# A change to a kernel

A Trainium2 kernel in raw Bass. Each change is traced through the code before it is run; then its result is given, and at the end why.

## The inputs

From the reference program:

~~~python
D_MODEL = 2048
BATCH = 1
SEQ = 256
DEPTH = 1
HEAD_DIM = 64
Q_BLOCK = 128
A_GROUPS = ((128, 1), (512, 4), (2048, 16))
A_HEADS_PER_GROUP = 4
A_HEADS = A_HEADS_PER_GROUP * len(A_GROUPS)
B_HEADS = 8
B_KV_HEADS = 2
B_WINDOW = 128
C_HEADS = 12
C_KV_HEADS = 2
CMP_BLOCK = 32
CMP_STRIDE = 16
CMP_HIDDEN = 256
SLC_BLOCK = 64
SLC_TOPK = 16
C_WINDOW = 512
N_BRANCHES = 3
D_FF = 5632
RMS_EPS = 1e-6
NEG_INF = -1e30
A_OUT = A_HEADS_PER_GROUP * HEAD_DIM
B_OUT = B_HEADS * HEAD_DIM
C_OUT = C_HEADS * HEAD_DIM
A_QKV_COLS = 3 * A_HEADS * HEAD_DIM
B_Q_COLS = B_HEADS * HEAD_DIM
B_KV_COLS = 2 * B_KV_HEADS * HEAD_DIM
C_Q_COLS = C_HEADS * HEAD_DIM
C_KV_COLS = 6 * C_KV_HEADS * HEAD_DIM
C_GATE_COLS = 3 * C_HEADS
GATE_COLS = N_BRANCHES * D_MODEL
IN_COLS = A_QKV_COLS + B_Q_COLS + B_KV_COLS + C_Q_COLS + C_KV_COLS + C_GATE_COLS + GATE_COLS
DEPTH_2 = 2
GRID_W = 64
D_MIX = D_MODEL
N_MIXERS = 4
D_GROUP = D_MIX // N_MIXERS
N_NA_HEADS = D_GROUP // HEAD_DIM
def setup_inputs(seed=0):
    out = dict(first_inputs(seed))
    for name, value in second_inputs(seed + 1).items():
        if name != "x":
            out[name + "_2"] = value
    return out
def setup_inputs(seed=0):
    import zlib
    import numpy as np
    out = dict(_drawn_inputs(seed))
    spreads = {}
    factors = {'qk_gain': 3.149,
     'sinks': 8.0,
     'cmp_pos': 8.0,
     'ffn2_norm': 2.83,
     'norm_g_2': 8.0,
     'b_ada_2': 7.006,
     'na_rel_bias_2': 8.0,
     'conv_b_2': 8.0,
     'conv_ln_g_2': 8.0,
     'conv_ln_b_2': 8.0,
     'final_g_2': 5.523}
    for name, (base, spread) in spreads.items():
        noise = np.random.default_rng([zlib.crc32(name.encode()), seed]).standard_normal(out[name].shape)
        drawn = base * np.exp(spread * noise) if base else spread * noise
        out[name] = __import__('jax').numpy.asarray(drawn.astype(out[name].dtype))
    for name, factor in factors.items():
        out[name] = (out[name] * factor).astype(out[name].dtype)
    return out
~~~

## The kernel

This version passes the check below. Parts that the changes do not touch are left out, as marked.

~~~python
from contextlib import ExitStack
from math import prod
import numpy as np
import concourse.bass as bass
from concourse import mybir
F32 = mybir.dt.float32
F32R = mybir.dt.float32r
ALU = mybir.AluOpType
ACT = mybir.ActivationFunctionType
AXX = mybir.AxisListType.X
P = 128
S = 256
TT = S // P
D = 2048
DC = D // P
FF = 5632
FC = FF // P
DH = 64
EPS = 1e-6
W2 = 2 * P
KC = 4
SLAB = KC * W2
RING = 4
SPLIT_FFN, SPLIT_MIX = 4, 3
WN, WK = 512, 2
DOWN = FC // WK
PARTS = ((0, 6), (6, 11))
ACT_CHUNKS = 4 * max(j1 - j0 for j0, j1 in PARTS)
NCMP, CMP_STRIDE, CMP_END = 15, 16, 31
TAPS = 31
SHIFT = 16
SQUARE = 32
GU_GROUPS, DOWN_GROUPS = FF // WN, D // WN
GU_SLABS = 16 * GU_GROUPS
FFN_SLABS, FFN_GROUPS = GU_SLABS + DOWN * DOWN_GROUPS, GU_GROUPS + len(PARTS) * DOWN_GROUPS
PART_DOWN = [2 * (j1 - j0) for j0, j1 in PARTS]
def part_of(j):
    return next(p for p, (j0, j1) in enumerate(PARTS) if j0 <= j < j1)
def gu_at(j):
    return 16 * j + DOWN_GROUPS * sum(PART_DOWN[:part_of(j)])
# ... lines 41 to 46 left out
PROJ, GATES, BRANCH, OUTG = 18, 24, 24, D // WN
BR_SLABS = 4 + 8 + 16
MIX_SLABS = 4 * PROJ + 1 + 8 + 4 * GATES + BR_SLABS + 8 * OUTG
# ... lines 50 to 52 left out
S_F1, S_MIX = 0, FFN_SLABS
S_F2 = S_MIX + MIX_SLABS
# ... lines 55 to 64 left out
    for first, runs in ((G_F1, ffn), (G_MIX, [-MIX_GROUPS]), (G_F2, ffn), (G_LAY[0], [-LAY_GROUPS]), (G_LAY[1], [-LAY_GROUPS])):
        start = 1 - pairs[-1] if pairs else 0
        for n in runs:
            pairs += [1 - start] * n if n > 0 else [(start + i) % 2 for i in range(-n)]
    return pairs
# ... lines 70 to 83 stand in the diff
    return S_MIX + 4 * p + 2 * min(max(p - CMP_P0, 0), CMP_STEPS)
S_CG = proj_at(PROJ)
S_GATES = S_CG + 1
CGW = DH
NORMED = {1: (0, 2, 0), 2: (2, 2, 0), 3: (4, 2, 0), 4: (6, 2, 1), 5: (8, 2, 1), 6: (10, 2, 1),
# ... lines 89 to 137 left out
    half = DH // 2
# ... lines 139 to 170 left out
AT = 2 * SLAB
SILU = AT + 2 * FC * S
ACTS = ACT_CHUNKS * S
ADA_RING = SILU + 2 * WN
ADA_ACC = ADA_RING + 2 * SLAB
# ... lines 176 to 203 left out
ODD = LT2 + 768
LATE_AT = SILU
UN = max(DIST + MIX_END - BASE_END, ADA_ACC + 2 * WN)
LNX = LPT
# ... lines 208 to 214 stand in the diff
assert RES + TT * D <= LSQ
assert LATE_AT + CONST_COLS - MIX_END <= UN
RAW_GROUPS = 2
XW = S + 2
# ... lines 219 to 223 left out
assert RAW + 2 * DC * XW <= UPAD and RAW + (2 * DC - 4) * XW <= DIAG
# ... lines 225 to 227 left out
    def mark(self, *key):
        key = key[0] if len(key) == 1 else key
        self.n += 1
        self.marks[key] = self.n
        return self.handle, 1
    def after(self, *key):
        key = key[0] if len(key) == 1 else key
        return self.handle, self.marks[key] if self.final else 1
def build(nc, a, out, const, marks, final):
    ctx = ExitStack()
    with ctx:
# ... lines 239 to 242 left out
        def sem(name):
            return ctx.enter_context(nc.semaphore(name))
        def signal(name):
            return Signal(sem(name), marks.setdefault(name, {}), final)
        x = sb("x_res", [P, TT, D])
        hx_at = nc.sbuf_base
        hx = sbr("h_split", [P, 2, DC, S])
        kcs = sb("kcs", [P, 3, NCMP])
        stage = sb("stage", [P, RING, SLAB])
# ... lines 252 to 259 left out
        rstd = sb("rstd", [P, 6, TT])
# ... lines 261 to 273 left out
        arena = sb("arena", [P, arena_pad + SHIFT + 3 * 2 * SLAB + UN])
        arena_at = nc.sbuf_base - (SHIFT + 3 * 2 * SLAB + UN) * 4
        h_plain = nc.alloc_sbuf_tensor_at("h_plain", [P, 2, DC, S], F32, offset=hx_at)
        def over(name, shape, dtype, at):
            return nc.alloc_sbuf_tensor_at(name, shape, dtype, offset=arena_at + 4 * at)
        ws = over("split_slabs", [P, SPLIT_FFN, 2, SLAB], F32R, 0)
        narrow_ws = over("narrow_split_slabs", [P, SPLIT_MIX, 2, SLAB], F32R, SHIFT)
        u_at = SHIFT + 3 * 2 * SLAB
        U = over("U", [P, UN], F32, u_at)
# ... lines 283 to 288 stand in the diff
        raw_last = over("raw_split_last", [P, XW], F32R, u_at + SILU)
        shift_out = sb("shift_out", [P, 2])
        norm_split = over("norm_split", [P, 2, 2, 2 * S], F32R, u_at + LEB)
        osp = over("heads_split", [P, 12, 2, S], F32R, u_at + OSP)
        msp = over("merged_split", [P, 2, DC, S], F32R, u_at + MSP)
        ps = ctx.enter_context(nc.psum_tensor("ps", [P, 8, 512], F32))
        def u(start, *shape):
            v = U[0:shape[0], start:start + prod(shape[1:])]
            if len(shape) == 3:
                v = v.rearrange("p (a b) -> p a b", a=shape[1])
            if len(shape) == 4:
                v = v.rearrange("p (a b c) -> p a b c", a=shape[1], b=shape[2])
            return v
        def cst(name, rows=P):
            lo, hi = CONST[name]
            if hi <= BASE_END:
                return base[0:rows, lo:hi]
            at = DIST + lo - BASE_END if hi <= MIX_END else LATE_AT + lo - MIX_END
            return U[0:rows, at:at + hi - lo]
# ... lines 308 to 314 stand in the diff
        yrs = u(YRS, P, S)
        merged = u(GT, P, 48, S)
        qk, vn = u(QK, P, 25, S), u(VN, P, TT, 9, P)
        oT = u(OT, P, 4, S)
        probs_at = [u(EB, P, EW[0]), u(EB + EW[0], P, EW[1])]
# ... lines 320 to 338 left out
        ident_in, const_in, gain_in, par_in, mix_in, late_in, small_in, final_in, out_done = (sem(n) for n in (
            "ident_in", "const_in", "gain_in", "par_in", "mix_in", "late_in", "small_in", "final_in", "out_done"))
        bias_sp, bias_pool, partner_in = sem("bias_sp"), sem("bias_pool"), sem("partner_in")
        gate_row_in, gate_in = sem("gate_row_in"), sem("gate_in")
        gate_row = nc.dram_tensor("gate_row", (2, D), F32, kind="Internal").ap()
        x_in = [sem(f"x_in{b}") for b in range(4)]
        x_first = sem("x_first")
        slab_in = [sem(f"slab_in{k}") for k in range(RING)]
        ada_in = [sem(f"ada_in{k}") for k in range(2)]
        slab_done = sem("slab_done")
        evacuated = sem("evacuated")
        silu_done = sem("silu_done")
# ... lines 351 to 356 stand in the diff
        joined = signal("raw_parts_joined")
        token_half, x_half, gained = (signal(n) for n in ("token_half", "x_half", "h_gained"))
        h_ready, turned, squared, mean_done, root_done, rstd_ready, scaled, rounded = (signal(n) for n in (
            "h_ready", "x_turned", "squared", "mean_done", "root_done", "rstd_ready", "scaled", "rounded"))
# ... lines 361 to 365 left out
        vec_out = signal("vector_results")
# ... lines 367 to 372 left out
        plain = set()
# ... lines 374 to 405 left out
        def stream():
# ... lines 407 to 437 left out
            for l in range(2):
# ... lines 439 to 446 left out
                for p, q0, q1 in OUT_ORDER:
                    wide_slabs(a["w_out_2"][l], p * WN, q0, q1)
        stream()
        assert len(slabs) == S_END
        loaded, _count = [], [0] * RING
        for n, parts in enumerate(slabs):
            _count[n % RING] += 16 * len(parts)
            loaded.append(_count[n % RING])
        out_slabs = {n for l in range(2) for n in range(S_LAY[l] + LAY_SLABS - 8 * OUTG, S_LAY[l] + LAY_SLABS)}
        in_wide_ring = lambda n: n < S_MIX or S_F2 <= n < S_LAY[0] or n in out_slabs
        stage_starts = (S_F1, S_F2 - 8 * OUTG, S_F2, S_LAY[0] + LAY_SLABS - 8 * OUTG, S_END - 8 * OUTG)
# ... lines 458 to 463 stand in the diff
        by_vector |= {S_LAY[l] + LAY_SLABS - 8 * OUTG + k for l in range(2) for k in (0, 1, 3)}
        nth, nth_pool, nth_vec, slot, before, _user, _k = {}, {}, {}, {}, {}, {}, 0
        last_branch = S_F2 - 8 * OUTG - 1
        for n in range(len(slabs)):
            if n in (S_F1, S_MIX, S_F2, S_LAY[0], min(out_slabs), S_LAY[1] + LAY_SLABS - 8 * OUTG):
# ... lines 469 to 471 left out
            if n in plain:
                continue
            ring_n = SPLIT_FFN if n < S_MIX or S_F2 <= n < S_LAY[0] else SPLIT_MIX
# ... lines 475 to 481 left out
            before[n] = _user.get(slot[n])
            if n >= S_MIX and _k < _new + ring_n:
                before[n] = max(_old.get(slot[n], 0), _old.get(slot[n] + _side, 0))
            if n == S_F2 + 3:
                before[n] = max(before[n], last_branch)
            _user[slot[n]] = _last = n
            _k += 1
        def slab_loaded(n):
            return slab_in[n % RING], loaded[n]
# ... lines 491 to 497 stand in the diff
            return sum(prod(dst.shape[1:]) * dst.shape[0] for dst, _ in slabs[n]) // P
        def acc(g):
            return ps[:, 2 * PAIR[g], :]
        def acc2(g):
            return ps[:, 2 * PAIR[g]:2 * PAIR[g] + 2, :]
        def gate_acc(f):
            return 1 - PAIR[(G_F1, G_F2)[f]]
# ... lines 505 to 614 left out
        def _(sp):
# ... lines 616 to 673 left out
            for l in range(2):
                for n in range(S_LAY[l], S_LAY[l] + LAY_SLABS):
                    load(n)
                    k = n - S_LAY[l] - 6
                    if k == 0:
                        sp.wait_ge(*(h_ready.after("cat", 0, 2) if l else rstd_ready.after(3)))
# ... lines 680 to 689 left out
                    if l == 1 and n == S_LAY[l] + 4 * PIECE + 16:
                        sp.wait_ge(*h_ready.after("cat", 1, 2))
# ... lines 692 to 698 left out
            for k in (2, 3, 4):
                store(k, vec_out.after("res", k))
            sp.wait_ge(out_done, 16 * len(FINAL_PARTS))
        @block.gpsimd
# ... lines 703 to 709 stand in the diff
                m0, m1 = 4 * b, 4 * b + 4
                if (l, b) == (0, 3):
                    m1 = DC - 1
                    nc.gpsimd.tensor_tensor(plain_h[:, m1, :], raw_part(l, 0, m1)[:, 0:S].bitcast(F32), raw_part(l, 1, m1)[:, 0:S].bitcast(F32), ALU.add
                                            ).then_inc(*joined.mark(l, "last"))
                lo_at = raw_views[l][2]
                parts = [raw_views[l][0][:, at + m0 * XW:at + m1 * XW].rearrange("p (c w) -> p c w", c=m1 - m0)[:, :, 0:S].bitcast(F32) for at in (0, lo_at)]
                nc.gpsimd.tensor_tensor(plain_h[:, m0:m1, :], parts[0], parts[1], ALU.add).then_inc(*joined.mark(l, b))
            for n in range(S_END):
                for l in range(2):
                    if n == S_LAY[l] + 2:
                        pool.wait_ge(slab_done, S_LAY[l])
# ... lines 722 to 724 left out
                if n == S_MIX + 8:
                    pool.wait_ge(slab_done, S_MIX)
# ... lines 727 to 730 left out
                if n == S_LAY[0] + MASKED:
                    pool.wait_ge(slab_done, S_LAY[0])
# ... lines 733 to 737 left out
                for l in range(2):
                    if n == S_LAY[l] + MASKED:
                        pool.wait_ge(*gained.after(3 + l, 3, 1))
                        if l == 1:
                            pool.wait_ge(*h_ready.after("cat", 0, 2))
# ... lines 743 to 748 left out
                        for k in range(4):
                            nc.gpsimd.tensor_tensor(nbias[:, 2 * k:2 * k + 2], bias_windows(k), mask, ALU.add).then_inc(*pool_out.mark(l, k))
        @block.tensor
        def _(pe):
# ... lines 753 to 760 left out
            def split_passes(bank, n, moving, first, last, chunks=KC, width=W2, col0=0, outs=2):
# ... lines 762 to 770 left out
                for c in range(outs):
                    for kk in range(chunks):
                        at = col0 + c * P
                        ins = mm(bank[:, c * S:(c + 1) * S], w[1][:, kk, at:at + P], moving(kk, 0),
                                 start=False, stop=last and c == outs - 1 and kk == chunks - 1)
                return ins
            def value_passes(bank, n, k):
# ... lines 778 to 785 left out
                for T in range(TT):
                    for kk in range(KC):
                        ins = mm(bank[:, T * W2:(T + 1) * W2], hx[:, 0, KC * k + kk, T * P:(T + 1) * P], w[1][:, kk, :],
# ... lines 789 to 808 left out
            def head_gates(g, n):
# ... lines 810 to 816 left out
                for kk in range(DC):
                    ins = mm(acc(g)[0:CGW, 0:S], w[1][:, kk, :], hx[:, 0, kk, :], start=False, stop=kk == DC - 1)
# ... lines 819 to 851 left out
            def first_product(g, n, r):
                def passes(k, which, i, first=False, last=False):
                    w = slab_part(n + k, which).rearrange("p (c w) -> p c w", c=KC)
                    for c in range(2):
                        for kk in range(KC):
                            ins = mm(acc(g)[:, c * S:(c + 1) * S], w[:, kk, c * P:(c + 1) * P], hx[:, i, KC * k + kk, :],
                                     start=first and c == 0 and kk == 0, stop=last and c == 1 and kk == KC - 1)
                    return ins
                def high(k):
                    pe.wait_ge(hi_done, nth[n + k])
                    pe.wait_ge(*rounded.after(r, k, 1))
                    passes(k, 0, 0, first=k == 0)
                    pe.wait_ge(*slab_split(n + k))
                    passes(k, 1, 0)
                def low(k):
                    pe.wait_ge(*h_ready.after(r, k))
                    passes(k, 0, 1, last=k == 3).then_inc(slab_done, 1)
# ... lines 869 to 874 left out
            def wide_passes(pair, n, stationary, first, last):
                w = [slab_part(n, i).rearrange("p (c w) -> p c w", c=WK) for i in range(2)]
                pe.wait_ge(hi_done, nth[n])
                for kk in range(WK):
                    for T in range(TT):
                        for i in range(2):
                            mm(ps[:, 2 * pair + T, :], stationary(kk, i)[:, T * P:(T + 1) * P], w[0][:, kk, :],
                               start=first and kk == 0 and i == 0, stop=False)
                pe.wait_ge(*slab_split(n))
                for kk in range(WK):
                    for T in range(TT):
# ... lines 886 to 891 stand in the diff
                    for kk in range(WK):
                        for T in range(TT):
                            ins = mm(ps[:, 2 * pair + T, :], hx[:, k, kk, T * P:(T + 1) * P], w[i][:, kk, :],
                                     start=first and kk == 0, stop=False)
                    return ins
                pe.wait_ge(hi_done, nth[n])
# ... lines 898 to 900 left out
                pe.wait_ge(*h_ready.after(0, 0, "first"))
                sweep(0, 1)
                pe.wait_ge(*slab_split(n))
                sweep(1, 0).then_inc(slab_done, 1)
            def last_passes(pair, n, stationary, r):
                w = [slab_part(n, i).rearrange("p (c w) -> p c w", c=WK) for i in range(2)]
                pe.wait_ge(hi_done, nth[n])
                for T in range(TT):
# ... lines 909 to 911 left out
                    if T == 0:
                        pe.wait_ge(*slab_split(n))
                    for kk in range(WK):
                        ins = mm(ps[:, 2 * pair + T, :], stationary(kk, 0)[:, T * P:(T + 1) * P], w[1][:, kk, :],
                                 start=False, stop=kk == WK - 1)
                    ins.then_inc(*(token_half.mark(r) if T == 0 else (slab_done, 1)))
            def tail_passes(pair, n, stationary, r):
                for T in range(TT):
                    for k in range(TAIL):
                        w = [slab_part(n + k, i).rearrange("p (c w) -> p c w", c=WK) for i in range(2)]
                        if T == 0:
                            pe.wait_ge(hi_done, nth[n + k])
# ... lines 924 to 926 left out
                        if T == 0:
                            pe.wait_ge(*slab_split(n + k))
                        for kk in range(WK):
                            ins = mm(ps[:, 2 * pair + T, :], stationary(k, kk, 0)[:, T * P:(T + 1) * P], w[1][:, kk, :],
                                     start=False, stop=k == TAIL - 1 and kk == WK - 1)
                        if T == 1:
                            ins.then_inc(slab_done, 1)
                        elif k == TAIL - 1:
                            ins.then_inc(*token_half.mark(r))
            def turn_x(r, b):
                if r > 0 and b > 0:
                    pe.wait_ge(*h_ready.after(r, b - 1))
                if r == 0 and b > 1:
                    pe.wait_ge(*h_ready.after(r, b - 2))
# ... lines 941 to 951 left out
            def ada_fold(f):
                pe.wait_ge(const_in, 16)
                pe.wait_ge(ada_summed, ADA_GROUPS * (f + 1))
                mm(ps[:, 4, 0:16 * ADA_GROUPS], fold, ada_sums, start=True, stop=True).then_inc(ada_folded, 1)
            def ffn(f, s0, g0, r):
                def between(i):
                    if i == ADA_AT[-1] + ADA_FOLD:
                        ada_fold(f)
                def gate_and_up(j):
                    for side in range(2):
                        g = g0 + up_group(j)
                        if side == 0 and j not in (PARTS[0][0], PARTS[1][0]):
                            pe.wait_ge(silu_done, GU_GROUPS * f + j)
                        elif g > 0:
                            pe.wait_ge(evacuated, g if side else g - 1)
                        for q in range(8):
                            n = s0 + gu_at(j) + 8 * side + q
                            if (f, j, side, q) == (0, 0, 0, 0):
                                opening_passes(gate_acc(f), n)
# ... lines 971 to 976 stand in the diff
                            if (f, j, side, q) == (0, 0, 1, 5):
                                turn_late_params()
                            if (f, j, side, q) == (1, 0, 0, 1):
                                turn_x(2, 3)
                            between(n - s0)
                def down(part):
                    s1, g1, per, last_j = s0 + down_at(part), g0 + down_group(part), PART_DOWN[part], GU_GROUPS * f + PARTS[part][1]
                    for d in range(DOWN_GROUPS):
                        if d == 0:
                            pe.wait_ge(silu_done, last_j)
# ... lines 987 to 1240 left out
            for l in range(2):
# ... lines 1242 to 1322 left out
                for p, q0, q1 in OUT_ORDER:
                    if q0 == 0:
                        pe.wait_ge(evacuated, g + p - 1)
                    for q in range(q0, q1):
                        if p == 0 and q in (0, 4, 6):
                            pe.wait_ge(*h_ready.after("cat", l, {0: 0, 4: 1, 6: 2}[q]))
# ... lines 1329 to 1342 left out
        def _(act):
            fn = nc.scalar.activation
            def chained(ins, *key):
                ins.then_inc(*act_out.mark(*key))
                act.wait_ge(*act_out.after(*key))
            act.dma_start(base[:, 0:P], const[:, 0:P]).then_inc(ident_in, 16)
            for b in range(4):
                cols = slice(b * WN, (b + 1) * WN)
# ... lines 1351 to 1354 left out
            nc.scalar.preload_act_table_set("silu_and_others")
            cursor = [0]
            def rounded_part(n):
                return fn(slab_part(n, 0, size(n)), stage[:, n % RING, 0:size(n)], ACT.Copy)
# ... lines 1359 to 1365 stand in the diff
                        rounded_part(m).then_inc(hi_done, 1)
                    cursor[0] += 1
            square_n = [0]
            def squares(r, b, tokens=range(TT)):
                if b == 3 and 0 in tokens:
                    nc.scalar.preload_act_table_set("sqrt_and_others")
                for T in tokens:
                    if r > 0 and b == 3 and T == 0:
                        act.wait_ge(*x_half.after(r))
                    elif r > 0:
# ... lines 1376 to 1382 left out
            def rstd_of(r):
                act.wait_ge(*mean_done.after(r))
                fn(root[:, r % 2, :], meansq[:, r % 2, :], ACT.Sqrt, bias=eps, scale=1.0 / D).then_inc(*root_done.mark(r))
# ... lines 1386 to 1399 left out
            def shift_h(r, b, shift):
                act.wait_ge(*scaled.after(r, b))
                act.wait_ge(slab_done, S_LAY[r - 3] + 4 * RAW_GROUPS - 4 + b + 1)
                for c in range(4):
                    m = 4 * b + c
                    last = fn(hx[:, 0, m, :], plain_h[:, m, :], ACT.Identity, bias=shift[:, m:m + 1])
                    if c % 2:
                        last.then_inc(*gained.mark(r, b, c // 2))
            def silu(f, j, s0, r):
                act.wait_ge(slab_done, s0 + gu_at(j) + 8)
                act.wait_ge(*rstd_ready.after(r))
                if f + j > 0:
                    act.wait_ge(act_turned, GU_GROUPS * f + j)
# ... lines 1413 to 1418 stand in the diff
                for k in range(2):
                    fn(ats[:, 0, (at + 2 * k) * S:(at + 2 * k + 2) * S], ps[:, 6 + k, :], ACT.Copy).then_inc(act_hi, 1)
            def late_params():
                act.wait_ge(small_in, SMALL)
                fn(lgt[:, 0, :], logit[:, :, :].rearrange("p a b -> p (a b)"), ACT.Abs).then_inc(*act_out.mark("labs"))
                act.wait_ge(*act_out.after("labs"))
                fn(lgt[:, 1, :], lgt[:, 0, :], ACT.Exp, scale=-1.0).then_inc(*act_out.mark("lexp"))
                act.wait_ge(*vec_out.after("par", 2))
                fn(cact[:, :], pcol("c_2", 0, DC), ACT.Silu).then_inc(*act_out.mark("cact"))
            def ffn_act(f, s0, g0, r):
                def gate_and_up(j):
                    for q in range(16):
                        round_upto(s0 + gu_at(j) + q)
# ... lines 1432 to 1436 left out
                            squares(2, 3)
                        if (f, j, q) == (1, 0, 7):
                            rstd_of(2)
                        if (f, j, q) == (0, 0, 8):
# ... lines 1441 to 1448 stand in the diff
                    per, last = PART_DOWN[part], part == len(PARTS) - 1
                    for i in range(per * DOWN_GROUPS):
                        round_upto(s0 + down_at(part) + i)
                        if i == 8:
                            round_act(f, PARTS[part][1] - 1)
# ... lines 1454 to 1691 left out
        def _(dve):
            v = nc.vector
            def chained(ins, *key):
                ins.then_inc(*vec_out.mark(*key))
                dve.wait_ge(*vec_out.after(*key))
# ... lines 1697 to 1702 left out
                chained(v.tensor_scalar(half, meansq[:, r % 2, :], -0.5 / D, -0.5 * EPS, ALU.mult, ALU.add), "half", r)
# ... lines 1704 to 1708 left out
            def finish(T):
# ... lines 1710 to 1713 left out
                chained(v.tensor_scalar(half, mean_T, -0.5 / D, -0.5 * EPS, ALU.mult, ALU.add), "half", 5, T)
# ... lines 1715 to 1719 left out
                for k, (t, lo, hi) in enumerate(FINAL_PARTS):
                    if t == T and k not in (1, 5):
                        part = u(RES, P, TT, D)[:, T, lo:hi]
# ... lines 1723 to 1733 left out
            def turn_block(r, b, a, ks=range(P // SQUARE)):
                tokens, cols = slice(a * SQUARE, (a + 1) * SQUARE), slice(b * WN, (b + 1) * WN)
# ... lines 1736 to 1739 left out
                for k in ks:
                    part = slice(k * SQUARE, (k + 1) * SQUARE)
# ... lines 1742 to 1764 left out
            def scale_h(l, b):
# ... lines 1766 to 1768 left out
                part, spread = plain_h[:, 4 * b:4 * b + 4, :], ps[:, 5, 0:S].unsqueeze(1).broadcast_to([P, 4, S])
                v.tensor_tensor(part, part, spread, ALU.mult).then_inc(*scaled.mark(3 + l, b))
            def rest_shifted(l, b):
# ... lines 1772 to 1776 left out
                last.then_inc(*h_ready.mark(3 + l, b))
            def norm_mix():
# ... lines 1779 to 1784 left out
                v.tensor_scalar(half_rstd[:, :], rstd[:, 1, :], 0.5, None, ALU.mult).then_inc(*vec_out.mark("half_rstd"))
# ... lines 1786 to 1807 left out
            def slab_lo(n):
                if n in by_vector:
                    dve.wait_ge(hi_done, nth[n])
                    v.tensor_tensor(slab_part(n, 1), stage[:, n % RING, :], slab_part(n, 0).bitcast(F32), ALU.subtract).then_inc(lo_vec, 1)
            def ada(f, m):
                b, k = m // 8, m % 8
# ... lines 1814 to 1820 stand in the diff
                    dve.wait_ge(ada_load, ADA_LOADS * f + m)
                    ins = v.scalar_tensor_tensor(total, w[:, 0, :], cact[:, 2 * k:2 * k + 1], total, ALU.mult, ALU.add)
                ins.then_inc(ada_step, 1)
                dve.wait_ge(ada_step, ADA_LOADS * f + m + 1)
                sums = ada_total if k == 7 else total
                v.scalar_tensor_tensor(sums, w[:, 1, :], cact[:, 2 * k + 1:2 * k + 2], total, ALU.mult, ALU.add).then_inc(ada_load, 1)
                if k == 7:
                    dve.wait_ge(ada_load, ADA_LOADS * f + m + 1)
                    v.transpose(total, ada_total).then_inc(ada_turned, 1)
                    dve.wait_ge(ada_turned, ADA_GROUPS * f + b + 1)
                    v.reduce_sum(ada_sums[:, 16 * b:16 * b + 16], total.rearrange("p (i r) -> p i r", r=SQUARE), AXX).then_inc(ada_summed, 1)
# ... lines 1832 to 1838 left out
            def ffn_vec(f, s0, g0, r):
                def gated(j):
                    at = GU_GROUPS * f + j
                    dve.wait_ge(slab_done, s0 + gu_at(j) + 16)
                    dve.wait_ge(silu_done, at + 1)
# ... lines 1844 to 1847 left out
                def turn_act(j, a):
                    rows = slice(a * SQUARE, (a + 1) * SQUARE)
                    src = u(SILU, P, TT, WN).rearrange("p t (c w) -> p t c w", c=4)
                    dst = ps[:, 6:8, :].rearrange("p k (c t s) -> p t (k c) s", c=2, t=TT)
                    if a == 0:
                        dve.wait_ge(evacuated, g0 + up_group(j) + 1)
                    for b in range(P // SQUARE):
                        turned_rows = slice(b * SQUARE, (b + 1) * SQUARE)
                        last = v.transpose(dst[turned_rows, :, :, rows], src[rows, :, :, turned_rows])
                    if a == P // SQUARE - 1:
                        last.then_inc(act_turned, 1)
                def rest_act(j):
                    at, first = GU_GROUPS * f + j, 4 * (j - PARTS[part_of(j)][0])
                    for k in range(2):
                        part = slice((first + 2 * k) * S, (first + 2 * k + 2) * S)
# ... lines 1863 to 1869 stand in the diff
                        if ADA_AT[m] == i:
                            ada(f, m)
                def residual(p, d):
                    xs, sums, done = x[:, :, d * WN:(d + 1) * WN], acc2(g0 + down_group(p) + d), s0 + down_at(p) + PART_DOWN[p] * (d + 1)
                    if (p, d) != (len(PARTS) - 1, DOWN_GROUPS - 1):
                        dve.wait_ge(slab_done, done)
                        v.scalar_tensor_tensor(xs, sums, 0.5, xs, ALU.mult, ALU.add).then_inc(evacuated, 1)
                    else:
                        dve.wait_ge(*token_half.after(r + 1))
                        v.scalar_tensor_tensor(xs[:, 0], sums[:, 0], 0.5, xs[:, 0], ALU.mult, ALU.add).then_inc(*x_half.mark(r + 1))
                        dve.wait_ge(slab_done, done)
                        v.scalar_tensor_tensor(xs[:, 1], sums[:, 1], 0.5, xs[:, 1], ALU.mult, ALU.add).then_inc(evacuated, 1)
                def gate_and_up(j):
                    follows = j not in (PARTS[0][0], PARTS[1][0])
                    for q in range(16):
                        if follows and q == 3:
                            gated(j - 1)
# ... lines 1887 to 1896 stand in the diff
                            rstd_of(r)
                        if (f, j, q) == (0, 0, 13):
                            late_params()
                        if (f, j, q) == (0, 1, 1):
# ... lines 1901 to 1903 left out
                def down(part):
                    j, per, last = PARTS[part][1] - 1, PART_DOWN[part], part == len(PARTS) - 1
# ... lines 1906 to 1930 left out
            def modulation(f):
                dve.wait_ge(ada_folded, f + 1)
                folded = ps[:, 4, 0:16 * ADA_GROUPS].rearrange("p (c a) -> p c a", a=P // SQUARE)
                for a in range(P // SQUARE):
                    part = slice(a * SQUARE, (a + 1) * SQUARE)
# ... lines 1936 to 1972 left out
            for p in range(PROJ + 1):
                if p < PROJ:
# ... lines 1975 to 1983 left out
                    if p in NORMED:
                        c0, n, _ = NORMED[p]
                        done = v.tensor_tensor(qk[:, c0:c0 + n, :], bank[:, 0:n * S].rearrange("p (c s) -> p c s", c=n), by_token(n), ALU.mult)
                    if p == CMP_GROUP:
                        done = v.tensor_tensor(u(CRAW, P, 2, S), bank.rearrange("p (c s) -> p c s", c=2), by_token(2), ALU.mult)
# ... lines 1989 to 2026 left out
            def of_heads(un, col, *shape):
                E, n = un["E"], prod(shape)
                both = E[:, 0:2 * un["width"]].rearrange("p (g w) -> p g w", g=2)[:, :, col:col + n]
# ... lines 2030 to 2050 left out
            def scale_rows(un):
                E, T = un["E"], un["T"]
# ... lines 2053 to 2140 left out
            for p in range(OUTG + 1):
# ... lines 2142 to 2144 left out
                if p > 0:
                    X, sums = x[:, :, (p - 1) * WN:p * WN], acc2(g + p - 1)
# ... lines 2147 to 2170 left out
            for l in range(2):
# ... lines 2172 to 2176 left out
                def raw_evacuate(q):
# ... lines 2178 to 2180 left out
                    parts = [upad[:, 2 * q + c, TAPS // 2:TAPS // 2 + S] for c in range(2)]
                    for c in range(2):
                        v.tensor_scalar(shift_out[:, c:c + 1], raw_out(l, q, c)[:, S:S + 1], 0.5, None, ALU.mult)
                        ins = v.tensor_tensor(parts[c], raw_out(l, q, c)[:, 0:S], rstd_b[:, :], ALU.mult)
                    ins.then_inc(evacuated, 1)
                    dve.wait_ge(evacuated, g0 + q + 1)
                    for c in range(2):
                        ins = v.tensor_scalar(parts[c], parts[c], 0.5, shift_out[:, c:c + 1], ALU.mult, ALU.add)
# ... lines 2189 to 2201 left out
                def taps(first_tap, last_tap):
                    for at in range(first_tap, min(last_tap, 4 * TAPS)):
# ... lines 2204 to 2206 left out
                        if k == 0:
                            ins = v.tensor_scalar(cy[:, c, :], src, col, pcol("conv_b_2", 4 * l + c), ALU.mult, ALU.add)
                        else:
                            dve.wait_ge(*vec_out.after("tap", l, c, k - 1))
                            ins = v.scalar_tensor_tensor(cy[:, c, :], src, col, cy[:, c, :], ALU.mult, ALU.add)
# ... lines 2212 to 2220 left out
                def evacuate(q):
# ... lines 2222 to 2224 left out
                    if q in (2, 3):
# ... lines 2226 to 2229 left out
                        ins = v.scalar_tensor_tensor(mid, u(LT2, P, 2, S), 1.0, mid, ALU.add, ALU.mult)
                    elif q in (4, 5):
                        ins = v.tensor_scalar(lq[:, c2:c2 + 2, :], k2, DH ** -0.5, None, ALU.mult)
                    elif q in (6, 7):
                        ins = v.tensor_copy(lq[:, 4 + c2:6 + c2, :], k2)
                    elif q in (8, 9, 14, 15):
                        which = 0 if q < 10 else TT
                        ins = v.tensor_copy(lv[:, which:which + TT, c2:c2 + 2, :], bank.rearrange("p (t c d) -> p t c d", t=TT, c=2))
                    elif q in (10, 11):
                        ins = v.tensor_scalar(lq[:, 8 + c2:10 + c2, :], k2, DH ** -0.5, None, ALU.mult)
                    elif q in (12, 13):
                        ins = v.tensor_copy(lq[:, 12 + c2:14 + c2, :], k2)
                    elif q in (16, 17):
                        ins = v.tensor_copy(fx[:, c2:c2 + 2, :], k2)
                    else:
                        dve.wait_ge(*act_out.after("lexp", l, q))
                        ins = v.scalar_tensor_tensor(lgate[:, 2 * (q - 18):2 * (q - 18) + 2, :], u(LT2, P, 2, S), 1.0, k2, ALU.add, ALU.mult)
# ... lines 2247 to 2278 left out
                def rotate(q):
                    c = 8 + 2 * (q - 10)
                    pair = lq[:, c:c + 2, :]
# ... lines 2282 to 2404 left out
                def residual(p):
# ... lines 2406 to 2408 left out
                    parts = (slice(0, 1), slice(1, 2)) if p == OUTG - 1 else (slice(0, TT),)
                    halves = p == OUTG - 1
                    for T in parts:
                        dve.wait_ge(*(token_half.after(4 + l) if halves and T.start == 0 else (slab_done, n + OUT_DONE[p])))
                        sums = acc2(g + p)[:, T, :]
# ... lines 2414 to 2461 left out
~~~

## The check

Each version is built for the chip and then run in the instruction-level simulator with its race detector on. The run must end, and the outputs must be finite and agree with the reference within bounds. A version can fail by a data race, a semaphore race, a deadlock, NaN or inf, wrong values, a read of memory that it has not written, or a refusal by the build. The simulator fills memory that was never written with NaN and refuses most reads of bytes that still belong to an earlier tile.

## Change 1, to the kernel above

~~~diff
--- before.py
+++ after.py
@@ -70,14 +70,13 @@
 PAIR = bank_pairs()
 ADA_GROUPS, ADA_LOADS = 12, 96
 ADA_FOLD = 4
-ADA_EARLY = 64
+ADA_SLABS = (2, 9, 11, 13, 14, 15)
 def ada_places():
-    free = [gu_at(j) + q for j in range(1, GU_GROUPS) for q in range(16) if q not in range(3, 9) and (j, q) >= (1, 9)]
-    early = [free[m * len(free) // ADA_EARLY] for m in range(ADA_EARLY)]
+    early = [gu_at(j) + q for j in range(1, GU_GROUPS) for q in ADA_SLABS]
     free = [down_at(p) + i for p in range(len(PARTS)) for i in range(10, DOWN_GROUPS * PART_DOWN[p] - (8 if p else 0))]
-    late = ADA_LOADS - ADA_EARLY
-    return sorted(early + [free[m * len(free) // late] for m in range(late)])
-ADA_AT = ada_places()
+    late = ADA_LOADS - len(early)
+    return early + [free[m * len(free) // late] for m in range(late)]
+ADA_AT = sorted(ada_places())
 PCOLS = (15, *range(15), 16, 17)
 CMP_P0, CMP_STEPS = 3, 4
 def proj_at(p):
@@ -208,7 +207,14 @@
 YRS = LPT + 512
 TAIL = 3
 FINAL_PARTS = ((0, 0, 1024), (0, 1024, 2048), (1, 0, 512), (1, 512, 1024), (1, 1024, 1536), (1, 1536, 2048))
-LGT = AT - SHIFT + 2 * ACTS
+STR_COLS = WN // 2
+STR_SLABS = (1, 3, 5, 7)
+COMB = AT - SHIFT + 2 * ACTS
+JOIN = COMB + 2 * 4 * len(STR_SLABS) * P
+PLAIN_RING = JOIN + len(STR_SLABS) * WK * S
+ADA_RUN = PLAIN_RING + 2 * 2 * 3 * STR_COLS
+LGT = ADA_RUN + WN
+assert LGT + 96 <= SILU
 MSP = GT + 16 * S
 GATE_B, FINAL_B, DIAG, RES = 0, 8192, CT, CY
 assert YRS + S <= LATE_AT and FINAL_B + D <= CT and DIAG + 2 * WN <= UPAD
@@ -283,6 +289,9 @@
         ats = over("act_split", [P, 2, ACTS], F32R, u_at + AT - SHIFT)
         blocks_r = sbr("blocks_split", [P, P])
         squares_split = over("squares_split", [P, 2, 2, 2 * S], F32R, u_at + SQ_SPLIT)
+        sums_plain = over("slab_sums", [P, SPLIT_FFN, 2, SLAB], F32, 0)
+        comb = over("combined_split", [P, 2, 4, len(STR_SLABS) * P], F32R, u_at + COMB)
+        pws = over("plain_split", [P, 2, 2, 3 * STR_COLS], F32R, u_at + PLAIN_RING)
         raw_views = [(nc.alloc_sbuf_tensor_at("raw_split_0", [P, DC * S + DC * XW], F32R, offset=hx_at),
                       nc.alloc_sbuf_tensor_at("raw_plain_0", [P, DC * S + DC * XW], F32, offset=hx_at), DC * S),
                      (over("raw_split_1", [P, 2 * DC * XW], F32R, u_at + RAW), over("raw_plain_1", [P, 2 * DC * XW], F32, u_at + RAW), DC * XW)]
@@ -308,7 +317,7 @@
         def pcol(name, j=0, n=1):
             return par[:, PCOL[name] + j:PCOL[name] + j + n]
         ident, ones, blocks, fold, eps = cst("ident"), cst("ones"), cst("blocks"), cst("fold"), cst("eps")
-        ada_total, ada_sums = u(ADA_ACC, P, WN), u(ADA_ACC + WN, P, 16 * ADA_GROUPS)
+        ada_run, ada_total, ada_sums = u(ADA_RUN, P, WN), u(ADA_ACC, P, WN), u(ADA_ACC + WN, P, 16 * ADA_GROUPS)
         lnx = u(LNX, P, S)
         lgt, w2 = u(LGT, P, 3, 32), u(W2C, P, 2, 2, DH)
         plain_h = u(CY, P, DC, S)
@@ -351,6 +360,8 @@
         hi_done, lo_pool, lo_vec = sem("hi_done"), sem("lo_pool"), sem("lo_vec")
         act_hi, act_lo = sem("act_hi"), sem("act_lo")
         act_turned = sem("act_turned")
+        slab_summed, plain_hi, plain_lo = sem("slab_summed"), sem("plain_hi"), sem("plain_lo")
+        gate_copied, gate_summed, comb_hi, comb_ready = sem("gate_copied"), sem("gate_summed"), sem("comb_hi"), sem("comb_ready")
         ada_step, ada_load = sem("ada_step"), sem("ada_load")
         ada_turned, ada_summed, ada_folded = sem("ada_turned"), sem("ada_summed"), sem("ada_folded")
         block_turned = signal("block_turned")
@@ -458,6 +469,10 @@
         by_vector = {n for n in wide if (n + (n > S_CG)) % 2 and n - max(s for s in stage_starts if s <= n) >= 4}
         by_vector |= {n for l in range(2) for n in range(S_LAY[l], S_LAY[l] + 4 * PIECE) if n - S_LAY[l] not in RAW_BY_POOL}
         by_vector |= {S_F2 + 1, S_F2 + 3}
+        by_vector -= {s + gu_at(j) + q for s in (S_F1, S_F2) for j in range(1, GU_GROUPS) for q in range(16)}
+        by_vector |= {s + gu_at(j) + q for s in (S_F1, S_F2) for j in range(1, GU_GROUPS) for q in (10, 15)}
+        summed = [s + gu_at(j) + q for s in (S_F1, S_F2) for j in range(1, GU_GROUPS) for q in STR_SLABS]
+        nth_sum = {n: k + 1 for k, n in enumerate(summed)}
         by_vector -= {s + gu_at(j) + 5 for s in (S_F1, S_F2) for j in range(1, GU_GROUPS) if j != PARTS[1][0]}
         by_vector -= {s + down_at(p) + 5 for s in (S_F1, S_F2) for p in range(len(PARTS))}
         by_vector |= {proj_at(p) + 2 for p in range(1, PROJ)} | {S_GATES + 4 * p + 2 for p in range(GATES)}
@@ -491,7 +506,15 @@
         def slab_split(n):
             return (lo_vec, nth_vec[n]) if n in by_vector else (lo_pool, nth_pool[n])
         def released(n):
+            if n in nth_sum:
+                return plain_lo, nth_sum[n]
             return (slab_done, n + 1) if n in plain else slab_split(n)
+        def plain_part(n, which):
+            return pws[:, nth_sum[n] % 2, which, :]
+        def sums_of(n):
+            return sums_plain[:, slot[n], 1, :]
+        def col_blocks(v):
+            return v.rearrange("p (b w) -> p b w", w=STR_COLS)
         def slab_part(n, which, width=SLAB):
             return (ws if in_wide_ring(n) else narrow_ws)[:, slot[n], which, 0:width]
         def size(n):
@@ -703,7 +726,8 @@
         def _(pool):
             def rest(n):
                 pool.wait_ge(hi_done, nth[n])
-                nc.gpsimd.tensor_tensor(slab_part(n, 1, size(n)), stage[:, n % RING, 0:size(n)],
+                whole = sums_of(n) if n in nth_sum else stage[:, n % RING, 0:size(n)]
+                nc.gpsimd.tensor_tensor(slab_part(n, 1, size(n)), whole,
                                         slab_part(n, 0, size(n)).bitcast(F32), ALU.subtract).then_inc(lo_pool, 1)
             def join_raw(l, b):
                 pool.wait_ge(*h_ready.after("raw", l, b))
@@ -886,6 +910,33 @@
                         ins = mm(ps[:, 2 * pair + T, :], stationary(kk, 0)[:, T * P:(T + 1) * P], w[1][:, kk, :],
                                  start=False, stop=last and kk == WK - 1)
                 ins.then_inc(slab_done, 1)
+            def summed_passes(pair, n, q, first, last):
+                m = STR_SLABS.index(q)
+                whole = [col_blocks(plain_part(n, i)) for i in range(2)]
+                sums = [col_blocks(slab_part(n, i)) for i in range(2)]
+                def tokens(kk, T):
+                    return lambda i: hx[:, i, WK * q + kk, T * P:(T + 1) * P]
+                def combined(s):
+                    return lambda i: comb[:, i, s, m * P:(m + 1) * P]
+                low, high = slice(0, STR_COLS), slice(STR_COLS, WN)
+                of_plain = ((tokens(0, 0), ps[:, 4, low]), (combined(3), ps[:, 2 * pair, low]), (tokens(1, 0), ps[:, 2 * pair, high]))
+                of_sums = ((combined(0), ps[:, 5, low]), (combined(1), ps[:, 5, high]), (combined(2), ps[:, 4, high]),
+                           (tokens(1, 1), ps[:, 2 * pair + 1, high]))
+                pe.wait_ge(plain_hi, nth_sum[n])
+                for k, (stationary, sums_to) in enumerate(of_plain):
+                    for i in range(2):
+                        mm(sums_to, stationary(i), whole[0][:, k, :], start=first and k == 0 and i == 0, stop=False)
+                pe.wait_ge(hi_done, nth[n])
+                for k, (stationary, sums_to) in enumerate(of_sums):
+                    for i in range(2):
+                        mm(sums_to, stationary(i), sums[0][:, k, :], start=first and k == 0 and i == 0, stop=False)
+                pe.wait_ge(plain_lo, nth_sum[n])
+                for k, (stationary, sums_to) in enumerate(of_plain):
+                    mm(sums_to, stationary(0), whole[1][:, k, :], start=False, stop=last and k == 2)
+                pe.wait_ge(*slab_split(n))
+                for k, (stationary, sums_to) in enumerate(of_sums):
+                    ins = mm(sums_to, stationary(0), sums[1][:, k, :], start=False, stop=last and k > 0)
+                ins.then_inc(slab_done, 1)
             def opening_passes(pair, n):
                 w = [slab_part(n, i).rearrange("p (c w) -> p c w", c=WK) for i in range(2)]
                 def sweep(i, k, first=False):
@@ -971,6 +1022,12 @@
                                 continue
                             if j == 0 and side == 0 and (q % 2 == 0 or (f, q) == (0, 1)):
                                 pe.wait_ge(*h_ready.after(r, q // 2))
+                            if n in nth_sum:
+                                if (j, q) == (1, STR_SLABS[0]):
+                                    pe.wait_ge(comb_ready, f + 1)
+                                summed_passes(gate_acc(f), n, q, q == STR_SLABS[0], q == 7)
+                                between(n - s0)
+                                continue
                             wide_passes(PAIR[g0] if side else gate_acc(f), n, lambda kk, i, q=q: hx[:, i, WK * q + kk, :], q == 0, q == 7)
                             if (f, j, side) == (0, 0, 0) and q in (1, 2):
                                 turn_first(1 + q)
@@ -1359,7 +1416,15 @@
             def round_upto(n):
                 while cursor[0] <= min(n, len(slabs) - 1):
                     m = cursor[0]
-                    if m not in plain:
+                    if m in nth_sum:
+                        k = nth_sum[m]
+                        act.wait_ge(*slab_loaded(m))
+                        if k > 2:
+                            act.wait_ge(slab_done, summed[k - 3] + 1)
+                        fn(plain_part(m, 0), stage[:, m % RING, STR_COLS:SLAB], ACT.Copy).then_inc(plain_hi, 1)
+                        act.wait_ge(slab_summed, k)
+                        fn(slab_part(m, 0), sums_of(m), ACT.Copy).then_inc(hi_done, 1)
+                    elif m not in plain:
                         act.wait_ge(*slab_loaded(m))
                         if before[m] is not None:
                             act.wait_ge(slab_done, before[m] + 1)
@@ -1413,6 +1478,20 @@
                 for T in range(TT):
                     last = fn(u(SILU, P, TT, WN)[:, T, :], ps[:, 2 * gate_acc(f) + T, :], ACT.Silu, scale=rstd[:, r, T:T + 1])
                 last.then_inc(silu_done, 1)
+            def copy_gate(f, j, s0):
+                act.wait_ge(slab_done, s0 + gu_at(j) + 8)
+                act.wait_ge(act_turned, GU_GROUPS * f + j)
+                fn(u(SILU + STR_COLS, P, STR_COLS), ps[:, 4, 0:STR_COLS], ACT.Copy).then_inc(gate_copied, 1)
+            def silu_summed(f, j, r):
+                act.wait_ge(gate_summed, (GU_GROUPS - 1) * f + j)
+                for T in range(TT):
+                    half = u(SILU, P, TT, WN)[:, T, :]
+                    last = fn(half, half, ACT.Silu, scale=rstd[:, r, T:T + 1])
+                last.then_inc(silu_done, 1)
+            def round_combined(f):
+                act.wait_ge(*vec_out.after("combined", f))
+                fn(comb[:, 0, :, :].rearrange("p s m -> p (s m)"), u(COMB + 4 * len(STR_SLABS) * P, P, 4 * len(STR_SLABS) * P), ACT.Copy
+                   ).then_inc(comb_hi, 1)
             def round_act(f, j):
                 act.wait_ge(act_turned, GU_GROUPS * f + j + 1)
                 at = 4 * (j - PARTS[part_of(j)][0])
@@ -1441,8 +1520,14 @@
                             act.wait_ge(const_in, 16)
                             fn(blocks_r[:, :], blocks, ACT.Copy).then_inc(*act_out.mark("blocks"))
                             rstd_of(0)
-                        if q == 11:
+                        if j == 0 and q == 11:
                             silu(f, j, s0, r)
+                        if j == 0 and q == 12:
+                            round_combined(f)
+                        if j > 0 and q == 11:
+                            copy_gate(f, j, s0)
+                        if j > 0 and q == 14:
+                            silu_summed(f, j, r)
                         if (f, j, q) == (0, 0, 15):
                             late_params()
                 def down(part):
@@ -1814,7 +1899,7 @@
                 dve.wait_ge(ada_in[m % 2], 16 * ((ADA_LOADS * f + m) // 2 + 1))
                 if k == 0 and ADA_GROUPS * f + b >= 1:
                     dve.wait_ge(ada_summed, ADA_GROUPS * f + b)
-                w, total = u(ADA_RING, P, 2, WK, WN)[:, m % 2], ps[:, 5, :]
+                w, total = u(ADA_RING, P, 2, WK, WN)[:, m % 2], ada_run
                 if k == 0:
                     ins = v.tensor_scalar(total, w[:, 0, :], cact[:, 0:1], None, ALU.mult)
                 else:
@@ -1863,7 +1948,44 @@
                         dve.wait_ge(act_hi, 2 * at + k + 1)
                         last = v.tensor_tensor(ats[:, 1, part], ps[:, 6 + k, :], ats[:, 0, part].bitcast(F32), ALU.subtract)
                     last.then_inc(act_lo, 1)
+                def sum_slab(n):
+                    dve.wait_ge(*slab_loaded(n))
+                    dve.wait_ge(slab_done, before[n] + 1)
+                    whole, sums = col_blocks(stage[:, n % RING, :]), col_blocks(sums_of(n))
+                    chained(v.tensor_tensor(sums[:, 0:2, :], whole[:, 0:1, :].broadcast_to([P, 2, STR_COLS]), whole[:, 1:3, :], ALU.subtract), "sum1", n)
+                    chained(v.tensor_tensor(sums[:, 2, :], whole[:, 2, :], sums[:, 0, :], ALU.subtract), "sum2", n)
+                    v.tensor_tensor(sums[:, 3, :], whole[:, 3, :], sums[:, 2, :], ALU.subtract).then_inc(slab_summed, 1)
+                    dve.wait_ge(plain_hi, nth_sum[n])
+                    v.tensor_tensor(plain_part(n, 1), stage[:, n % RING, STR_COLS:SLAB], plain_part(n, 0).bitcast(F32), ALU.subtract
+                                    ).then_inc(plain_lo, 1)
+                def combine():
+                    n = len(STR_SLABS)
+                    dve.wait_ge(*h_ready.after(r, 3))
+                    both = u(JOIN, P, n, WK * S)
+                    parts = [hx[:, i, :, :].bitcast(F32).rearrange("p (m c) s -> p m (c s)", m=n)[:, :, WK * S:2 * WK * S] for i in range(2)]
+                    chained(v.tensor_tensor(both, parts[0], parts[1], ALU.add), "joined", f)
+                    a11, a21, a12, a22 = (both[:, :, k * P:(k + 1) * P] for k in range(4))
+                    s1, s3, s2, s4 = (u(COMB + (4 + s) * n * P, P, n, P) for s in range(4))
+                    v.tensor_tensor(s3, a21, a11, ALU.subtract)
+                    chained(v.tensor_tensor(s1, a21, a22, ALU.add), "comb1", f)
+                    chained(v.tensor_tensor(s2, s1, a11, ALU.subtract), "comb2", f)
+                    v.tensor_tensor(s4, a12, s2, ALU.subtract).then_inc(*vec_out.mark("combined", f))
+                def rest_combined():
+                    n = 4 * len(STR_SLABS) * P
+                    dve.wait_ge(comb_hi, f + 1)
+                    v.tensor_tensor(comb[:, 1, :, :].rearrange("p s m -> p (s m)"), u(COMB + n, P, n),
+                                    comb[:, 0, :, :].rearrange("p s m -> p (s m)").bitcast(F32), ALU.subtract).then_inc(comb_ready, 1)
+                def sum_gate(j):
+                    dve.wait_ge(gate_copied, (GU_GROUPS - 1) * f + j)
+                    part, pair = u(SILU, P, 4, STR_COLS), 2 * gate_acc(f)
+                    fifth = col_blocks(ps[:, 5, :])
+                    chained(v.tensor_tensor(part[:, 2, :], part[:, 1, :], ps[:, 4, STR_COLS:WN], ALU.add), "gate2", f, j)
+                    chained(v.tensor_tensor(part[:, 0:4:3, :], part[:, 2:3, :].broadcast_to([P, 2, STR_COLS]), fifth, ALU.add), "gate3", f, j)
+                    chained(v.tensor_tensor(part[:, 2, :], part[:, 3, :], fifth[:, 0, :], ALU.add), "gate4", f, j)
+                    v.tensor_tensor(u(SILU, P, TT, WN), u(SILU, P, TT, WN), ps[:, pair:pair + 2, :], ALU.add).then_inc(gate_summed, 1)
                 def between(i):
+                    if s0 + i in nth_sum:
+                        sum_slab(s0 + i)
                     if f == 0 or i not in (1, 3):
                         slab_lo(s0 + i)
                     for m in range(ADA_LOADS):
@@ -1887,10 +2009,16 @@
                         if (j, q) == (PARTS[1][0], 3):
                             residual(0, DOWN_GROUPS - 1)
                         between(gu_at(j) + q)
-                        if follows and 4 <= q < 8:
-                            turn_act(j - 1, q - 4)
+                        if follows and 5 <= q < 9:
+                            turn_act(j - 1, q - 5)
                         if follows and q == 11:
                             rest_act(j - 1)
+                        if j > 0 and q == 12:
+                            sum_gate(j)
+                        if j == 0 and q == 11:
+                            combine()
+                        if j == 0 and q == 12:
+                            rest_combined()
                         if (j, q) == (0, 7):
                             mean(r)
                         if (j, q) == (0, 9):
~~~

### Trace

1. The diff in order.
- `ADA_SLABS` puts 60 ada steps at q 2, 9, 11, 13, 14, 15 of j = 1..10, leaving 36 late.
- COMB, JOIN, PLAIN_RING and ADA_RUN are laid in U, and LGT moves.
- Views `sums_plain`, `comb`, `pws`; `ada_run` replaces bank 5.
- Seven semaphores are added.
- `by_vector` for j ≥ 1 becomes q 10 and 15; `nth_sum` numbers 80 slabs.
- `released` uses `plain_lo` for summed slabs, and Pool's `rest` reads `sums_of`.
- PE gains `summed_passes` (banks 4, 5 and the gate pair).
- ACT gains two roundings, `copy_gate`, `silu_summed`, `round_combined`.
- DVE gains `sum_slab`, `combine`, `rest_combined`, `sum_gate`; `turn_act` moves to q 5..8.

2. Space. ACTS = 24·256 = 6144. COMB = 2048−16+12288 = 14320, where `ats` ends. `comb` takes 4096, so JOIN = 18416. JOIN takes 2048, so PLAIN_RING = 20464. That takes 3072, so ADA_RUN = 23536 and LGT = 24048. LGT+96 = 24144 ≤ SILU = 24576. Nothing overlaps within this list. SQ_SPLIT and other U tenants are left out; no clash can be read from printed lines.

3. PSUM starts. In `summed_passes` only k == 0 carries a start: bank 4 (plain) and bank 5 (sums). Are 2·pair and 2·pair+1 ever cleared? Slab q = 0 is not in STR_SLABS and still runs `wide_passes(..., q == 0, ...)`, whose start clears both banks. Bank 5 high and bank 4 high first come after their bank's start at q = 1, so their bits are clear and they overwrite, as the Trainium skill's PSUM page states for a write without first_mm. Even slabs accumulate normally. Stops at q = 7 reach all four banks: plain k 2, sums k 1, 2, 3.

4. Algebra. Blocks of the slab: whole 0..3 = B11, B12, B21, B22. Sums: B11−B12, B11−B21, B21−B11+B12, B22−B21+B11−B12. `both` takes chunks 2,3 of each four, matching WK·q for q = 1, 3, 5, 7; k·P gives A11, A21, A12, A22. `comb` order is s1, s3, s2, s4. This is Winograd's form with B's columns exchanged: bank 4 low = A11·B12, 4 high = P6, 5 low = P5, 5 high = P7.
The direct terms are s4·B21 in C11, A12·B22 in C12 and A22·sum3 in C22.

5. `sum_gate`. part1 = P1; part2 = P1+P6 = U2; parts 0 and 3 = U2+P5 and U2+P7; then part2 = U3+P5. Adding the pair gives C11 = U2+P5+s4·B21, C12 = P1+A12·B22, C21 = U3+P5, C22 = U3+A22·sum3. All four are right. Dependent steps are `chained`. The slice `0:4:3` names 0 and 3. Each tensor_tensor has one PSUM input.

6. Plain ring. k = 1, 2 use slots 1, 0 without a wait. k = 3 waits `summed[0]+1`, its slot's previous user; k = 80 waits `summed[77]+1`, also two back. DVE's low part follows `plain_hi`; the stage is released on `plain_lo`, after ACT's plain copy and all three sum operations. Closed.

7. Sum slot. DVE waits `slab_done, before[n] + 1` before writing `ws[slot][1]`. ACT's rounding omits that wait but follows `slab_summed, k`, which follows it. Pool waits `hi_done` and subtracts elementwise in place over the same bytes. PE waits `slab_split(n)`. One `hi_done` increment per slab remains, so `nth` holds.

8. combine. DVE waits `h_ready.after(r, 3)`, writes JOIN, then s3, s1, s2, s4 in the second half of comb. ACT waits "combined"; s3 precedes two chained operations. `rest_combined` waits `comb_hi, f + 1` and overwrites exactly the temporary, COMB+2048. PE waits `comb_ready, f + 1` at (1, 1). For f = 1 the old readers are past.

9. Banks 4 and 5 across j. ACT copies bank 4 after `gu_at(j)+8`; DVE reads banks 4, 5 and the pair after `gate_copied`, 10f+j. PE's next gate at j+1 waits `silu_done`, which follows `gate_summed`. For j = 6, PE's part-0 down product already waited `silu_done` for j = 5. Meanwhile PE is on the up pair, and transposes use banks 6, 7. At j = 1, could DVE's late parameters at (0,0,13) still read a bank? ACT reaches slab (1,1) only after `late_params`, which waits "par", 2, and DVE's `sum_slab` comes after its own late work. Lines 1901-1903, from (0,1,1) on, are hidden. `ada_fold` uses bank 4 in the last down part, after all gates.

10. SILU region. `copy_gate` waits `act_turned` = 11f+j, meaning `turn_act(j-1)` has read it. That completes at q = 8 on DVE. DVE then needs only slabs up to 7 from ACT, so a `round_act` placed as for the old q = 7 still finds it. Its exact line is left out.

11. Deadlock. ACT at q = 14 waits DVE's q = 12. DVE up to there needs, among others, `hi_done` for slab 10, rounded earlier, `act_hi` from `round_act`, `gate_copied` from q = 11, and ada loads. ACT's rounding of slab 14 waits PE slab 10, which needs DVE's q = 10 low part and the up bank, freed by `gated(j-1)` at q = 3. At q = 1 each of ACT and DVE waits in turn: plain, sums, hi; `sum_slab` increments `slab_summed` before waiting `plain_hi`. No cycle. At (6, 1) the slot's predecessor is a down slab whose activations are already split.

12. Ada. In-place steps keep `ada_step`/`ada_load`; the transpose reads `ada_total` into `ada_run` after its last reader. The first step moves from (1,9) to (1,2), and three stand consecutively at 13, 14, 15. `cact` comes from ACT at (0,0,15); the wait on it before (1,2) and SP's load placement are left out. Printed lines show no failure.

13. Legality. Matmul operands are F32R, the moving one 128 by 256, outputs 1 KiB within a bank. Pool touches only SBUF. Winograd's cancellation adds modest fp32 rounding, while the hi/lo split is kept.

14. Weighing: no fault follows from the printed lines. The riskiest new access is the reuse of banks 4 and 5, closed by `gate_summed` before `silu_done`. Remaining doubt lies in the hidden ada load order, the `cact` wait and hidden U tenants. The forecast is a pass.

Verdict before the run: it passes the check (chance of passing: 70 in 100).

### Result

The version passed the check. It also gave the right result on a Trainium2 chip.

## Why change 1 passed

A near version read memory that it had not written, or went out of bounds:

~~~text
RuntimeError: Attempt to read data for sbuf tensor h_plain_49 (id: 31) accessed memory that's potentially conflicting with
  - h_split (line 248, 
~~~

From that version to this one:

~~~diff
--- before.py
+++ after.py
@@ -1963,5 +1963,5 @@
                     dve.wait_ge(*h_ready.after(r, 3))
                     both = u(JOIN, P, n, WK * S)
-                    parts = [h_plain[:, i, :, :].rearrange("p (m c) s -> p m (c s)", m=n)[:, :, WK * S:2 * WK * S] for i in range(2)]
+                    parts = [hx[:, i, :, :].bitcast(F32).rearrange("p (m c) s -> p m (c s)", m=n)[:, :, WK * S:2 * WK * S] for i in range(2)]
                     chained(v.tensor_tensor(both, parts[0], parts[1], ALU.add), "joined", f)
                     a11, a21, a12, a22 = (both[:, :, k * P:(k + 1) * P] for k in range(4))
~~~

The easiest place to break was `combine()`, which reads the split activations as plain F32. The matmuls take those bytes as `hx`, named `h_split`. `h_plain` is a second tensor at `offset=hx_at`, with the same shape. The near version read `h_plain[:, i, :, :]` and was refused: "Attempt to read data for sbuf tensor h_plain_49" conflicting "with - h_split".

The passing line reads `hx[:, i, :, :].bitcast(F32)`: same bytes, but under the tensor that owns them. The rule comes from the check and the message: in the simulator most reads must go through the tensor whose data the bytes hold. The skill pages state no such rule. Both views address the same bytes, so harm on a chip from the near version is unlikely; not run.

The other new overlays keep to it. `sums_of` is written and read as `sums_plain` before Pool writes the `ws` view that PE reads. The combined sums are written and read through `u(COMB + ...)` before `comb[:, 1, ...]` replaces them. ACT's rounded halves are read back by `.bitcast(F32)` of `comb` and `plain_part`.

The arithmetic also holds: with columns exchanged, U2+P5+s4·B21 reduces to A11·B11+A12·B21. Banks 4 and 5 are reused only after `gate_summed`, then `silu_done`.

The trace in hindsight. The forecast was right. Steps 3 to 5 and 9 decided it: the starts, the block algebra and the reuse of banks 4 and 5 recount correctly, as do COMB = 14320, LGT = 24048 and `summed[77]`. No step is proven false. The gap is the view name. Step 8 follows the wait on `h_ready` and the bytes in JOIN and `comb`, but never asks under which tensor `hx` is read. Step 7 says "in place over the same bytes" without noting the change from `sums_plain` to `ws`. Steps 2, 9, 10 and 12 leaned on left-out lines: other U tenants, the hidden DVE work at (0,0,13) and (0,1,1), the place of `round_act`, the `cact` wait and the ada loads. The pass settles those doubts for the simulator, and the chip run gave the right result.

To carry over. When a change adds a read or an overlay on aliased SBUF, check for each read which named tensor last wrote those bytes, and that the read uses that tensor or a bitcast of it, as well as checking address and order.
